# A change to a kernel

A Trainium2 kernel in Tile. Each change is traced through the code before it is run; then its result is given, and at the end why.

## The inputs

From the reference program:

~~~python
D_MODEL = 1024
BATCH = 1
SEQ = 512
DEPTH = 2
CHUNK = 64
N_MIXERS = 2
GLA_HEADS = 4
GLA_DK = D_MODEL // 2
GLA_DV = D_MODEL
GLA_DK_HEAD = GLA_DK // GLA_HEADS
GLA_DV_HEAD = GLA_DV // GLA_HEADS
GLA_GATE_RANK = 16
GLA_GATE_TAU = 16.0
GLA_IN_WIDTH = 2 * GLA_DK + 2 * GLA_DV + GLA_GATE_RANK
ATT_HEADS = 16
ATT_HEAD_DIM = D_MODEL // ATT_HEADS
LEFT_CHUNKS = 8
BAND = (LEFT_CHUNKS + 1) * CHUNK
MAX_REL = 128
N_REL = 2 * MAX_REL + 1
D_FF = 4 * D_MODEL
DEEPNORM_ALPHA = (2.0 * DEPTH) ** 0.25
DEEPNORM_BETA = (8.0 * DEPTH) ** -0.25
LN_EPS = 1e-5
RMS_EPS = 1e-6
NEG_INF = -1e30
N_GLA_LAYERS = (DEPTH + 1) // 2
N_ATT_LAYERS = DEPTH // 2
kernel_name = "hybrid_gla_chunkattn_deepnorm_adaln"
_drawn_inputs = setup_inputs
def setup_inputs(seed: int = 0) -> dict:
    key = jax.random.key(seed)
    ks = jax.random.split(key, 16)
    nrm = lambda k, shape, s: jax.random.normal(k, shape, jnp.float32) * s
    D = D_MODEL
    return {
        "x": nrm(ks[0], (BATCH, SEQ, D), 1.0),
        "c": nrm(ks[1], (BATCH, D), 1.0),
        "w_ada": nrm(ks[2], (DEPTH, D, 6 * D), 0.1 * D ** -0.5),
        "b_ada": nrm(ks[3], (DEPTH, 6 * D), 0.02),
        "ln_g": 1.0 + nrm(ks[4], (DEPTH, 2, D), 0.02),
        "ln_b": nrm(ks[5], (DEPTH, 2, D), 0.02),
        "gla_w_in": nrm(ks[6], (N_GLA_LAYERS, D, GLA_IN_WIDTH), D ** -0.5),
        "gla_w_gk2": nrm(ks[7], (N_GLA_LAYERS, GLA_GATE_RANK, GLA_DK), GLA_GATE_RANK ** -0.5),
        "gla_b_gk": nrm(ks[8], (N_GLA_LAYERS, GLA_DK), 0.1),
        "gla_g_norm": 1.0 + nrm(ks[9], (N_GLA_LAYERS, GLA_HEADS, GLA_DV_HEAD), 0.02),
        "gla_w_out": nrm(ks[10], (N_GLA_LAYERS, GLA_DV, D), DEEPNORM_BETA * GLA_DV ** -0.5),
        "att_w_in": nrm(ks[11], (N_ATT_LAYERS, D, 3 * D), D ** -0.5),
        "att_b_in": nrm(ks[12], (N_ATT_LAYERS, 3 * D), 0.02),
        "att_rel_bias": nrm(ks[13], (N_ATT_LAYERS, ATT_HEADS, N_REL), 0.2),
        "att_w_out": nrm(ks[14], (N_ATT_LAYERS, D, D), DEEPNORM_BETA * D ** -0.5),
        "ff_w1": nrm(jax.random.fold_in(ks[15], 0), (DEPTH, D, D_FF), D ** -0.5),
        "ff_w2": nrm(jax.random.fold_in(ks[15], 1), (DEPTH, D_FF, D), DEEPNORM_BETA * D_FF ** -0.5),
    }
def setup_inputs(seed=0):
    import zlib
    import numpy as np
    out = dict(_drawn_inputs(seed))
    spreads = {}
    factors = {'gla_b_gk': 6.713, 'gla_g_norm': 8.0, 'att_b_in': 7.867, 'att_rel_bias': 7.52}
    for name, (base, spread) in spreads.items():
        noise = np.random.default_rng([zlib.crc32(name.encode()), seed]).standard_normal(out[name].shape)
        drawn = base * np.exp(spread * noise) if base else spread * noise
        out[name] = __import__('jax').numpy.asarray(drawn.astype(out[name].dtype))
    for name, factor in factors.items():
        out[name] = (out[name] * factor).astype(out[name].dtype)
    return out
~~~

## The kernel

This version passes the check below. Parts that the changes do not touch are left out, as marked.

~~~python
from contextlib import ExitStack
import concourse.bass as bass
import concourse.tile as tile
import concourse.bass_isa as bass_isa
from concourse import mybir
from concourse.masks import make_identity
from concourse._compat import with_exitstack
F32 = mybir.dt.float32
F32R = mybir.dt.float32r
U32 = mybir.dt.uint32
AF = mybir.ActivationFunctionType
ALU = mybir.AluOpType
AX = mybir.AxisListType
P = 128
D = 1024
S = 512
KT = D // P
HT = S // 2
ALPHA = 4.0 ** 0.25
LN_EPS = 1e-5
RMS_EPS = 1e-6
NEG = -1e30
TAU = 16.0
C_ADA = 0
C_LNG = 96
C_LNB = 128
C_BGK = 160
C_GN = 164
C_BQ = 172
C_BK = 180
N_COL = 188
SH1, SC1, G1, SH2, SC2, G2 = range(6)
class InOrder:
    def __init__(self, tc, eng):
        self.tc, self.eng, self.prev = tc, eng, None
    def __getattr__(self, name):
        f = getattr(self.eng, name)
        def g(*a, **k):
            r = f(*a, **k)
            i = getattr(r, "ins", None)
            if i is not None:
                if self.prev is not None:
                    self.tc.add_manual_dep(i, self.prev.name,
                                           mybir.DependencyInfo(mybir.DependencyClass.NoSync, mybir.DependencyReason.DATA),
                                           reason="order")
                self.prev = i
            return r
        return g
@with_exitstack
def trunk(ctx, tc, xT, c, ada, cols, gk1, gk2, w_qk, w_v, w_g, w_go, a_qk, a_v, a_bv, a_tab,
          a_win, a_o, f1, f2, out):
    nc = tc.nc
    V, A, G, T = (InOrder(tc, e) for e in (nc.vector, nc.scalar, nc.gpsimd, nc.tensor))
    const = ctx.enter_context(tc.tile_pool(name="const", bufs=1))
    xpool = ctx.enter_context(tc.tile_pool(name="xpool", bufs=1))
    act = ctx.enter_context(tc.tile_pool(name="act", bufs=26))
    rawp = ctx.enter_context(tc.tile_pool(name="rawp", bufs=5))
    wp = ctx.enter_context(tc.tile_pool(name="wp", bufs=4))
    psp = ctx.enter_context(tc.tile_pool(name="psp", bufs=8, space=bass.MemoryType.PSUM))
    uid = [0]
    def nm(s):
        uid[0] += 1
        return f"{s}{uid[0]}"
    def bank():
        return psp.tile([P, S], F32, tag="ps", name=nm("ps"))
    def act_r():
        return act.tile([P, 2, S], F32R, tag="act", name=nm("ar"))
    def act_f():
        return act.tile([P, 2, S], F32, tag="act", name=nm("af"))
    def tt(eng, o, a, b, op):
        eng.tensor_tensor(out=o, in0=a, in1=b, op=op)
    def stt(o, a, s, b, op0, op1):
        V.scalar_tensor_tensor(out=o, in0=a, scalar=s, in1=b, op0=op0, op1=op1)
    def lo_of(eng, o, x, hi):
        return eng.tensor_tensor(out=o, in0=x, in1=hi.bitcast(F32), op=ALU.subtract)
    def mm3(ps, lhs, rhs, start, stop):
        T.matmul(ps, lhs[0], rhs[0], start=start, stop=False)
        T.matmul(ps, lhs[0], rhs[1], start=False, stop=False)
        T.matmul(ps, lhs[1], rhs[0], start=False, stop=stop)
    def tab_ln():
        A.preload_act_table_set("natural_log_exp_and_others")
    col = const.tile([P, N_COL], F32, name="col")
    csil = act.tile([P, D], F32, tag="act", name="csil")
    nc.sync.dma_start(out=csil, in_=c.to_broadcast([P, D]))
    A.activation(out=csil, in_=csil, func=AF.Silu)
    tab_ln()
    xs = [xpool.tile([P, S], F32, name=f"x{k}") for k in range(KT)]
    mods = const.tile([P, 2, 48], F32, name="mods")
    bq8 = const.tile([P, 8], F32, name="bq8")
    eps_rms = const.tile([P, 1], F32, name="eps_rms")
    ident = const.tile([P, P], F32, name="ident")
    ones_c = const.tile([P, P], F32, name="ones_c")
    ones_h = const.tile([P, P], F32, name="ones_h")
    def ada_unit(l, t, k):
        raw = rawp.tile([P, D], F32, tag="raw", name=nm("raw"))
        nc.sync.dma_start(out=raw, in_=ada[l, t * 8 + k])
        if (l, t, k) == (0, SH1, 0):
            nc.sync.dma_start(out=col, in_=cols)
            for ll in range(2):
                for ty in (SC1, G1, SC2, G2):
                    b = C_ADA + ll * 48 + ty * 8
                    G.tensor_scalar(out=col[:, b:b + 8], in0=col[:, b:b + 8], scalar1=1.0, scalar2=None, op0=ALU.add)
            G.tensor_scalar(out=bq8, in0=col[:, C_BQ:C_BQ + 8], scalar1=0.125, scalar2=None, op0=ALU.mult)
        if t == SC1 and l == 0:
            nc.sync.dma_start(out=xs[k], in_=xT[k * P:(k + 1) * P, :])
        i = t * 8 + k
        V.scalar_tensor_tensor(out=raw, in0=raw, scalar=1.0, in1=csil, op0=ALU.mult, op1=ALU.mult,
                               accum_out=mods[:, l, i:i + 1])
        tt(V, mods[:, l, i:i + 1], mods[:, l, i:i + 1], col[:, C_ADA + l * 48 + i:C_ADA + l * 48 + i + 1], ALU.add)
    def mod(l, t, k):
        return mods[:, l, t * 8 + k:t * 8 + k + 1]
    plan = []
    state = {"pos": 0, "look": 0}
    ready_w, ready_f = [], []
    def emit_unit():
        kind, what = plan[state["pos"]]
        state["pos"] += 1
        if kind == "a":
            ada_unit(*what)
            return
        raw = rawp.tile([P, D], F32, tag="raw", name=nm("raw"))
        nc.sync.dma_start(out=raw, in_=what)
        if kind in "ef":
            hi = act.tile([P, D], F32R, tag="act", name=nm("fhi"))
            lo = act.tile([P, D], F32R, tag="act", name=nm("flo"))
        else:
            hi = wp.tile([P, D], F32R, tag="whi", name=nm("whi"))
            lo = wp.tile([P, D], F32R, tag="wlo", name=nm("wlo"))
        if kind == "s":
            for q in range(2):
                A.copy(out=hi[:, q * S:(q + 1) * S], in_=raw[:, q * S:(q + 1) * S])
        else:
            A.copy(out=hi, in_=raw)
        lo_of(G if kind in "ps" else V, lo, raw, hi)
        (ready_f if kind == "f" else ready_w).append((hi, lo))
    def fill(n=None):
        n = state["look"] if n is None else n
        while len(ready_w) < n and state["pos"] < len(plan):
            emit_unit()
    later = []
    def next_w(f=True):
        for _ in range(2):
            if later:
                later.pop(0)()
        fill(1)
        r = ready_w.pop(0)
        if f:
            fill()
        return r
    def add_units(units, adas=(), per=1, kind="w"):
        adas = list(adas)
        for u in units:
            plan.append((kind, u))
            for _ in range(per):
                if adas:
                    plan.append(("a", adas.pop(0)))
        for a in adas:
            plan.append(("a", a))
    def add_out(units, fgs, adas=(), early=False, pool=0):
        adas = list(adas)
        for i, u in enumerate(units):
            if fgs and early and i > 3:
                plan.append(("f", fgs[i - 4]))
            plan.append(("e" if early and i < 4 else "p" if i < pool else "w", u))
            if fgs and not early and 1 < i < 6:
                plan.append(("f", fgs[i - 2]))
            if adas and i < 4:
                plan.append(("a", adas.pop(0)))
        for a in adas:
            plan.append(("a", a))
    def ada_list(l, *ts):
        return [(l, t, k) for t in ts for k in range(8)]
    for k in range(KT):
        plan.append(("a", (0, SH1, k)))
        plan.append(("a", (0, SC1, k)))
        plan.append(("s", w_qk[k]))
    add_units([w_v[k] for k in range(8)], ada_list(0, G1))
    add_units([w_g[k] for k in range(8)], ada_list(0, SC2, SH2), 2, kind="p")
    fg1 = lambda l: [f1[l, m] for m in range(4)]
    add_out([w_go[k] for k in range(8)], fg1(0), pool=2)
    def add_mlp(l, fgs, ad):
        ad = list(ad)
        for m in range(4, 8):
            plan.append(("w", f1[l, m]))
            plan.extend(("a", x) for x in ad[m - 4:m - 3])
        rest = [u for g in range(3) for u in [f2[l, g * 8 + m] for m in range(8)] + [f1[l, g * 8 + 8 + m] for m in range(8)]]
        add_units(rest, ad[4:])
        add_out([f2[l, 24 + m] for m in range(8)], fgs)
    add_mlp(0, [a_qk[0], a_qk[8], a_qk[1], a_qk[9]], ada_list(0, G2) + ada_list(1, SH1, SC1, G1, SC2, SH2, G2))
    add_units([a_v[k] for k in range(8)])
    for p in range(2, 8):
        add_units([a_qk[p], a_qk[8 + p]])
    add_out([a_o[k] for k in range(8)], fg1(1), early=True)
    add_mlp(1, [], [])
    def wk(w, k, n=P):
        return w[0][:, k * n:(k + 1) * n], w[1][:, k * n:(k + 1) * n]
    def uk(u, k, lo=0, hi=S):
        return u[k][:, 0, lo:hi], u[k][:, 1, lo:hi]
    def mtile(u, f=True):
        w = next_w(f)
        ps = bank()
        for k in range(KT):
            mm3(ps, wk(w, k), uk(u, k), k == 0, k == KT - 1)
        return ps
    def ln_cols(l, i, nxt):
# ... lines 206 to 209 left out
        if nxt is not None:
# ... lines 211 to 213 left out
            a1 = const.tile([P, 8], F32, name=nm("a1"))
            b1 = const.tile([P, 8], F32, name=nm("b1"))
            tt(G, a1, g, mS, ALU.mult)
            tt(G, b1, b, mS, ALU.mult)
            tt(G, b1, b1, mH, ALU.add)
            ag = const.tile([P, 8], F32, name=nm("ag"))
            ab = const.tile([P, 8], F32, name=nm("ab"))
            G.tensor_scalar(out=ag, in0=g, scalar1=ALPHA, scalar2=None, op0=ALU.mult)
            G.tensor_scalar(out=ab, in0=b, scalar1=ALPHA, scalar2=None, op0=ALU.mult)
            r.update(a=a1, b1=b1, ag=ag, ab=ab)
        return r
    cur = {}
    def boundary(src, l, gt, open_lnt, mk_cols, fg_evac, events=None, final=False):
        lnc = mk_cols()
        acc = act_f()
        accz, accq = acc[:, 0, :], acc[:, 1, :]
        shs = act_f()
        shift = shs[:, 0, :]
        nsq = [0]
        def sq_of(x, n):
            q = shs[:, 1, 0:n]
            if n < S:
                nsq[0] += 1
                q = shs[:, 1, (nsq[0] % 2) * HT:(nsq[0] % 2 + 1) * HT]
            A.activation(out=q, in_=x, func=AF.Square)
            return q
        pss, wts, left = {}, {}, {}
        def part(m, ks):
            if m not in pss:
                wts[m] = next_w(False)
                pss[m] = bank()
                left[m] = KT
            for k in ks:
                mm3(pss[m], wk(wts[m], k), uk(src, k), left[m] == KT, left[m] == 1)
                left[m] -= 1
        def ev(m):
            stt(xs[m], pss[m], mod(l, gt, m), xs[m], ALU.mult, ALU.add)
            if m == 1:
                tt(V, accz, xs[0], xs[1], ALU.add)
        def shift_mm():
            pm = bank()
            T.matmul(pm, ones_h, accz, start=True, stop=True)
            A.copy(out=shift, in_=pm)
            for j in (4, 5, 6, 7):
                tt(G, xs[j], xs[j], shift, ALU.subtract)
            for j in (0, 1):
                tt(V, xs[j], xs[j], shift, ALU.subtract)
        for e in (events or [(0, range(8)), (1, range(8)), (2, range(8)), "shift", (3, range(8))]):
            if e == "shift":
                shift_mm()
                continue
            if callable(e):
                e()
                continue
            part(*e)
            m = e[0]
            if left[m] == 0:
                ev(m)
                if m < 3:
                    fill(3)
        lnt = open_lnt()
        fill(4)
        ws = [next_w(False) for _ in range(4)]
        for m in (2, 3):
            tt(V, xs[m], xs[m], shift, ALU.subtract)
        tt(V, accz, xs[0], xs[1], ALU.add)
        A.activation(out=accq, in_=xs[0], func=AF.Square)
        tt(G, accq, accq, sq_of(xs[1], S), ALU.add)
        for m in (2, 3):
            tt(V, accz, accz, xs[m], ALU.add)
            tt(G, accq, accq, sq_of(xs[m], S), ALU.add)
        def half_mm(m, hf, ps, j):
            o = ps[:, j * HT:(j + 1) * HT]
            for k in range(KT):
                mm3(o, wk(ws[m - 4], k), uk(src, k, hf * HT, (hf + 1) * HT), k == 0, k == KT - 1)
        def half_ev(m, hf, ps, j):
            hs = slice(hf * HT, (hf + 1) * HT)
            xh = xs[m][:, hs]
            stt(xh, ps[:, j * HT:(j + 1) * HT], mod(l, gt, m), xh, ALU.mult, ALU.add)
            q = sq_of(xh, HT)
            tt(V, accz[:, hs], accz[:, hs], xh, ALU.add)
            tt(V if m == 7 or (final and hf and m > 5) else G, accq[:, hs], accq[:, hs], q, ALU.add)
        st = {}
        def tl(tag, bufs=2):
            return lnt.tile([P, HT], F32, tag=tag, bufs=bufs, name=nm(tag))
        def stats1(hf):
            hs = slice(hf * HT, (hf + 1) * HT)
            ps = bank()
            dm = ps[:, 0:HT]
            qm = ps[:, HT:S]
            T.matmul(dm, ones_c, accz[:, hs], start=True, stop=True)
            T.matmul(qm, ones_c, accq[:, hs], start=True, stop=True)
            d2 = tl("d2")
            A.activation(out=d2, in_=dm, func=AF.Square)
            mn = tl("mn", 1)
            A.copy(out=mn, in_=dm)
            tt(V, xs[0][:, hs], xs[0][:, hs], dm, ALU.subtract)
            ve = tl("ve", 1)
            stt(ve, qm, LN_EPS, d2, ALU.add, ALU.subtract)
            for k in (1, 3, 5, 7):
                tt(G, xs[k][:, hs], xs[k][:, hs], mn, ALU.subtract)
            ln = tl("d2")
            A.activation(out=ln, in_=ve, func=AF.Ln)
            y0 = tl("y0", 1)
            A.activation(out=y0, in_=ln, func=AF.Exp, scale=-0.5)
            for k in (2, 4):
                tt(V, xs[k][:, hs], xs[k][:, hs], dm, ALU.subtract)
            st[hf] = dm, ve, y0
        def stats2(hf):
            hs = slice(hf * HT, (hf + 1) * HT)
            dm, ve, y0 = st[hf]
            t = tl("d2")
            tt(V, t, y0, y0, ALU.mult)
            tt(V, xs[6][:, hs], xs[6][:, hs], dm, ALU.subtract)
            stt(t, t, -0.5, ve, ALU.mult, ALU.mult)
            y = tl("y")
            stt(y, t, 1.5, y0, ALU.add, ALU.mult)
            st[hf] = y
            for k in (1, 3, 5, 7):
                tt(G, xs[k][:, hs], xs[k][:, hs], y, ALU.mult)
        un = None if final else [act_r() for _ in range(KT)]
        us = {}
        def ap1(hf, p):
            ks = (2 * p, 2 * p + 1)
            hs = slice(hf * HT, (hf + 1) * HT)
            k = ks[0]
            tt(V, xs[k][:, hs], xs[k][:, hs], st[hf], ALU.mult)
            for k in ks:
                xh = xs[k][:, hs]
                a1, b1 = lnc["a"][:, k:k + 1], lnc["b1"][:, k:k + 1]
                us[k] = tl("u", 4)
                A.activation(out=un[k][:, 0, hs], in_=xh, func=AF.Identity, scale=a1, bias=b1)
                if k % 2:
                    V.tensor_scalar(out=us[k], in0=xh, scalar1=a1, scalar2=b1, op0=ALU.mult, op1=ALU.add)
                else:
                    A.activation(out=us[k], in_=xh, func=AF.Identity, scale=a1, bias=b1)
        def ap2(hf, p):
            hs = slice(hf * HT, (hf + 1) * HT)
            for k in (2 * p, 2 * p + 1):
                lo_of(V, un[k][:, 1, hs], us[k], un[k][:, 0, hs])
        def out_tile(hf, k, dve):
            hs = slice(hf * HT, (hf + 1) * HT)
            g, b = lnc["g"][:, k:k + 1], lnc["b"][:, k:k + 1]
            if k % 2 == 0:
                tt(V, xs[k][:, hs], xs[k][:, hs], st[hf], ALU.mult)
            o = tl("u", 4)
            if dve:
                V.tensor_scalar(out=o, in0=xs[k][:, hs], scalar1=g, scalar2=b, op0=ALU.mult, op1=ALU.add)
            else:
                A.activation(out=o, in_=xs[k][:, hs], func=AF.Identity, scale=g, bias=b)
            nc.sync.dma_start(out=out[k * P:(k + 1) * P, hs], in_=o)
        pa = {}
        for m in range(4, 8):
            pa[m] = bank()
            half_mm(m, 0, pa[m], 0)
            half_ev(m, 0, pa[m], 0)
        pb = {m: bank() for m in range(4, 8)}
        half_mm(4, 1, pb[4], 0)
        stats1(0)
        stats2(0)
        half_ev(4, 1, pb[4], 0)
        half_mm(5, 1, pb[5], 0)
        if final:
            order = (0, 1, 2, 4, 3, 6, 5, 7)
            for m in (5, 6, 7):
                if m > 5:
# ... lines 380 to 399 left out
        half_ev(7, 1, pb[7], 0)
        fw = [ready_f.pop(0) for _ in range(4)]
        def fg(hf, pf, ks):
            for k in ks:
                for i in range(4):
                    mm3(pf[i // 2][:, (i % 2) * HT:(i % 2 + 1) * HT], wk(fw[i], k), uk(un, k, hf * HT, (hf + 1) * HT),
                        k == 0 and i % 2 == 0, k == KT - 1 and i % 2 == 1)
        fa = [bank(), bank()]
        fg(0, fa, (0, 1))
# ... lines 409 to 421 left out
        for hf, pf in ((0, fa), (1, fb)):
            fill(1 + hf)
            rest = None
            for i in range(4):
                nxt = fg_evac(i, pf[i // 2][:, (i % 2) * HT:(i % 2 + 1) * HT], hf * HT, (hf + 1) * HT, True)
                if rest:
                    rest()
                rest = nxt
            rest()
        for k in range(KT):
            later.append(lambda k=k: A.activation(out=xs[k], in_=xs[k], func=AF.Identity, scale=lnc["ag"][:, k:k + 1],
                                                  bias=lnc["ab"][:, k:k + 1]))
        return un
    def gla():
        es = ExitStack()
        gc = es.enter_context(tc.tile_pool(name="gc", bufs=1))
        gt = es.enter_context(tc.tile_pool(name="gt", bufs=2))
        gk2_sb = gc.tile([48, S], F32, name="gk2_sb")
        gk_raw = gc.tile([P, KT, 16], F32, name="gk_raw")
        gk_sb = gc.tile([48, S], F32, name="gk_sb")
        rmask = gc.tile([P, S], F32, name="rmask")
        sel = gc.tile([P, S], F32, name="sel")
        at = [gc.tile([P, S], F32, name=f"at{i}") for i in range(2)]
        u = [act_r() for _ in range(KT)]
        pss = [bank() for _ in range(8)]
        for k in range(KT):
            w = next_w()
            A.activation(out=u[k][:, 0, :], in_=xs[k], func=AF.Identity, scale=mod(0, SC1, k), bias=mod(0, SH1, k))
            uf = gt.tile([P, S], F32, tag="t1", name=nm("uf"))
            V.tensor_scalar(out=uf, in0=xs[k], scalar1=mod(0, SC1, k), scalar2=mod(0, SH1, k), op0=ALU.mult, op1=ALU.add)
            lo_of(V, u[k][:, 1, :], uf, u[k][:, 0, :])
            for m in range(8):
# ... lines 454 to 458 left out
            if k == 1:
# ... lines 460 to 463 left out
                gk_t = wp.tile([P, D], F32R, tag="whi", name="gk_w")
# ... lines 465 to 491 left out
        A.copy(out=gk_sb, in_=pg[0:48, :])
# ... lines 493 to 497 left out
        def prep(h):
# ... lines 499 to 501 left out
            e = gt.tile([P, S], F32, tag="t1", name=nm("e"))
            A.activation(out=e, in_=pz, func=AF.Abs, bias=bcol)
            L = gt.tile([P, S], F32, tag="t2", name=nm("L"))
# ... lines 505 to 508 left out
            cum = gt.tile([P, 4, P], F32, tag="t3", name=nm("cum"))
            cumf = cum.rearrange("p b t -> p (b t)")
            V.tensor_tensor_scan(out=cumf, data0=rmask, data1=L, initial=0.0, op0=ALU.mult, op1=ALU.add)
            M = gt.tile([P, 4, P], F32, tag="t2", name=nm("M"))
            Mf = M.rearrange("p b t -> p (b t)")
            tt(V, M, cum, cum[:, :, 63:64].to_broadcast([P, 4, P]), ALU.subtract)
            dd = gc.tile([P, 3], F32, name=nm("dec"))
            tt(V, dd, M[:, 0:3, 127:128].rearrange("p a b -> p (a b)"),
               cum[:, 1:4, 63:64].rearrange("p a b -> p (a b)"), ALU.add)
            e1 = gt.tile([P, S], F32, tag="t1", name=nm("e1"))
            e2 = gt.tile([P, S], F32, tag="t3", name=nm("e2"))
# ... lines 520 to 530 left out
        def s1(h):
# ... lines 532 to 547 left out
            kt = gt.tile([P, 3 * P], F32, tag="kt", bufs=2, name=nm("kt"))
# ... lines 549 to 568 left out
        def s3a(h):
# ... lines 570 to 572 left out
            for d in range(2):
# ... lines 574 to 580 left out
                s = gt.tile([P, S], F32, tag="t1", name=nm("s"))
# ... lines 582 to 584 left out
            sqa = gt.tile([P, S], F32, tag="t3", name=nm("sqa"))
            tt(V, sqa, sq[0], sq[1], ALU.add)
            sqs[h] = sqa
        def s3b(h):
            ofs[h] = act_f()
            for d in range(2):
                c0 = C_GN + h * 2 + d
                stt(ofs[h][:, d, :], pos_[h][d], col[:, c0:c0 + 1], ys[h], ALU.mult, ALU.mult)
        o, ys, ofs = [], {}, {}
        def s4a(h):
            pm = bank()
            T.matmul(pm, ones_h, sqs[h], start=True, stop=True)
            y0 = gt.tile([P, S], F32, tag="y0", name=nm("y0"))
            A.activation(out=y0, in_=pm, func=AF.Ln, bias=eps_rms)
            A.activation(out=y0, in_=y0, func=AF.Exp, scale=-0.5)
            ve = gt.tile([P, S], F32, tag="t2", name=nm("ve"))
            V.tensor_scalar(out=ve, in0=pm, scalar1=RMS_EPS, scalar2=None, op0=ALU.add)
            t = gt.tile([P, S], F32, tag="t1", name=nm("t"))
            tt(V, t, y0, y0, ALU.mult)
            stt(t, t, -0.5, ve, ALU.mult, ALU.mult)
            stt(y0, t, 1.5, y0, ALU.add, ALU.mult)
            ys[h] = y0
        def s4b(h):
            rr = [act_r(), act_r()]
            for d in range(2):
                tt(V, sgs[h][:, d, :], sgs[h][:, d, :], ofs[h][:, d, :], ALU.mult)
                A.copy(out=rr[d][:, 0, :], in_=sgs[h][:, d, :])
            for d in range(2):
                lo_of(V, rr[d][:, 1, :], sgs[h][:, d, :], rr[d][:, 0, :])
            o.extend(rr)
        gps = {}
        def gmm(m):
            if m % 2 == 0:
                sgs[m // 2] = act_f()
            gps[m] = mtile(u, m < 6)
        def silu(m):
            A.activation(out=sgs[m // 2][:, m % 2, :], in_=gps[m], func=AF.Silu)
        def vpass(n, hooks):
            pv = [bank() for _ in range(4)]
# ... lines 624 to 630 left out
            for i in range(4):
                if i % 2:
                    V.tensor_copy(v[i][:, n, :], pv[i])
                else:
                    A.copy(out=v[i][:, n, :], in_=pv[i])
        nop = lambda: None
        vpass(0, [lambda: prep(0), lambda: prep(1), nop, nop])
        vpass(1, [lambda: prep(2), lambda: prep(3), lambda: s1(0), lambda: s1(1)])
        seq = {0: [lambda: silu(0), lambda: s2(0)],
               1: [lambda: silu(1), lambda: s3a(0), lambda: s2(1)],
               2: [lambda: silu(2), lambda: s1(2), lambda: s3a(1)],
               3: [lambda: silu(3), lambda: s2(2), lambda: s1(3), tab_ln, lambda: s4a(0), lambda: s4a(1), lambda: s3b(0), lambda: s3b(1)],
               4: [lambda: silu(4), lambda: s2(3), lambda: s3a(2), lambda: s4b(0)],
               5: [lambda: silu(5), lambda: s3a(3), lambda: s4b(1)],
               6: [tab_ln, lambda: s4a(2), lambda: s3b(2), lambda: s4a(3), lambda: fill(3), lambda: s4b(2), lambda: s3b(3), lambda: silu(6)],
               7: [lambda: silu(7), lambda: s4b(3), tab_ln]}
        for m in range(8):
            gmm(m)
            for f in seq[m]:
                f()
        ev = [(0, range(4)), (1, range(4)), (0, (4, 5)), (1, (4, 5)), (0, (6, 7)), (1, (6, 7)), (2, range(8)), (3, range(4)), "shift", (3, range(4, 8))]
        return o, ev, es
    qs, ks = [None] * 8, [None] * 8
    def hi_lo(t, f, h0, h1):
        A.copy(out=t[:, 0, h0:h1], in_=f[:, h0:h1])
        lo_of(V, t[:, 1, h0:h1], f[:, h0:h1], t[:, 0, h0:h1])
    def evac_qk(p, is_k, ps, h0, h1, split=False):
        lst = ks if is_k else qs
        if lst[p] is None:
            lst[p] = act_r()
        t = lst[p]
        f = cur["tmp"].tile([P, S], F32, tag="h32", bufs=2, name=nm("f"))
        if is_k:
            b, sc = col[:, C_BK + p:C_BK + p + 1], 1.0
        else:
            b, sc = bq8[:, p:p + 1], 0.125
        A.activation(out=f[:, h0:h1], in_=ps, func=AF.Identity, scale=sc, bias=b)
        if split:
            return lambda: hi_lo(t, f, h0, h1)
        hi_lo(t, f, h0, h1)
    def att(u):
        es = ExitStack()
        ac = es.enter_context(tc.tile_pool(name="ac", bufs=1))
        ab_ = es.enter_context(tc.tile_pool(name="ab", bufs=2))
        cur["tmp"] = ab_
        vt = [ac.tile([P, 8, 192], F32, name=f"vt{i}") for i in range(4)]
        for i in range(4):
            G.memset(vt[i][:, :, 64:128], 1.0)
        tab_c = ac.tile([P, 16], F32, name="tab_c")
        nc.sync.dma_start(out=tab_c, in_=a_tab.to_broadcast([P, 16]))
        ng = ac.tile([P, 16], F32, name="ng")
        G.tensor_scalar(out=ng, in0=tab_c, scalar1=-1.0, scalar2=None, op0=ALU.mult)
        sab = {}
        def s_pre(h):
            sA, sB = act_f(), act_f()
            b = sB[:, 0, 256:S]
            nc.sync.dma_start(out=b, in_=a_win[h])
            G.memset(b[64:128, 0:64], NEG)
            sab[h] = sA, sB, b
        W = [S, 384, 256, P]
        st, mbs, sps = {}, {}, {}
        def s_mm(h):
            p, r0 = h // 2, (h % 2) * 64
            rows = slice(r0, r0 + 64)
            q, k = qs[p], ks[p]
            pss = [bank()[:, 0:S], bank()[:, 0:384]]
            pl = bank()
            pss += [pl[:, 0:256], pl[:, 256:S]]
            for j in range(4):
                ps = pss[j]
                n = max(W[j], 256)
                mm3(ps[:, 0:n], (k[rows, 0, j * P:(j + 1) * P], k[rows, 1, j * P:(j + 1) * P]),
                    (q[rows, 0, S - n:S], q[rows, 1, S - n:S]), True, True)
            sps[h] = pss
        def s_a(h):
            sA, sB, b = sab[h]
            sAf = sA.rearrange("p a b -> p (a b)")
            s = [sAf[:, 0:S], sAf[:, S:S + 384], sB[:, 0, 0:256], sAf[:, S + 384:2 * S]]
            for j in range(4):
                ps = sps[h][j]
                off = max(W[j], 256) - W[j]
                nb = min(W[j], 256)
                stt(s[j][:, 0:nb], ps[:, off:off + nb], ng[:, h:h + 1], b[:, 0:nb], ALU.add, ALU.add)
                if W[j] > 256:
                    A.copy(out=s[j][:, 256:W[j]], in_=ps[:, 256:W[j]])
            mx = sB[:, 1, :]
            V.tensor_copy(mx[:, 0:P], s[0][:, 0:P])
            tt(V, mx[:, P:S], s[0][:, P:S], s[1], ALU.max)
            tt(V, mx[:, 256:S], mx[:, 256:S], s[2], ALU.max)
            tt(V, mx[:, 384:S], mx[:, 384:S], s[3], ALU.max)
            mb = ab_.tile([P, S], F32, tag="mb", name=nm("mb"))
            G.partition_all_reduce(mb, mx, P, bass_isa.ReduceOp.max)
            tt(G, s[0], s[0], mb, ALU.subtract)
            st[h] = (s, sAf)
            mbs[h] = mb
        def s_b(h):
            s_b1(h)
            s_b2(h)
        def s_b1(h):
            s, sAf = st[h]
            mb = mbs[h]
            tt(V, s[1], s[1], mb[:, P:S], ALU.subtract)
            tt(V, s[2], s[2], mb[:, 256:S], ALU.subtract)
            tt(V, s[3], s[3], mb[:, 384:S], ALU.subtract)
        def s_b2(h):
            s, sAf = st[h]
            A.activation(out=sAf, in_=sAf, func=AF.Exp)
            A.activation(out=s[2], in_=s[2], func=AF.Exp)
        def pv(h):
            p = h // 2
            c0 = (h % 2) * 64
            ps = bank()
            s = st[h][0]
            for j in range(4):
                T.matmul(ps[:, j * P:S], vt[j][:, p, c0:c0 + P], s[j], start=(j == 0), stop=(j == 3))
            return ps
        o = []
        fin = {}
        def fin1(p, pa, pb):
            s = ab_.tile([P, S], F32, tag="h32", name=nm("s"))
            A.copy(out=s[0:64, :], in_=pa[64:128, :])
            A.copy(out=s[64:128, :], in_=pb[0:64, :])
            y = ab_.tile([P, S], F32, tag="mb", name=nm("y"))
            A.activation(out=y, in_=s, func=AF.Ln)
            A.activation(out=y, in_=y, func=AF.Exp, scale=-1.0)
            fin[p] = s, y, pa, pb
        def fin2(p):
            s, y, pa, pb = fin[p]
            tt(V, s, s, y, ALU.mult)
            V.tensor_scalar(out=s, in0=s, scalar1=-1.0, scalar2=2.0, op0=ALU.mult, op1=ALU.add)
            tt(V, y, y, s, ALU.mult)
            tt(V, s[0:64, :], pa[0:64, :], y[0:64, :], ALU.mult)
            tt(V, s[64:128, :], pb[64:128, :], y[64:128, :], ALU.mult)
        def fin3(p):
            s = fin[p][0]
            r = act_r()
            A.copy(out=r[:, 0, :], in_=s)
            lo_of(V, r[:, 1, :], s, r[:, 0, :])
            o.append(r)
        def finish(p, pa, pb):
            fin1(p, pa, pb)
            fin2(p)
            fin3(p)
        bv = act_f()
        nc.sync.dma_start(out=bv.rearrange("p a b -> p (a b)"), in_=a_bv.to_broadcast([P, D]))
        def vpass(n, hooks):
# ... lines 777 to 784 left out
            for i in range(4):
                ov = vt[i][:, n * 4:(n + 1) * 4, :].rearrange("p a (b c) -> p a b c", c=64)[:, :, 0:3:2, :]
                tt(V, ov, pvb[i].rearrange("p (a b c) -> p a b c", b=2, c=64),
                   bv[:, n, :].rearrange("p (a b c) -> p a b c", b=2, c=64), ALU.add)
        def both(*fs):
            def f():
                for x in fs:
                    x()
            return f
        nop = lambda: None
        s_pre(0)
        s_pre(1)
        vpass(0, [nop, nop, lambda: s_mm(0), lambda: s_a(0)])
        vpass(1, [lambda: s_mm(1), both(lambda: s_b(0), lambda: s_a(1)), nop, nop])
        prev = None
        for p in range(6):
            pq = mtile(u, False)
            s_pre(2 * p + 2)
            s_pre(2 * p + 3)
            if prev:
                fin1(*prev)
                fin2(p - 1)
            s_b1(2 * p + 1)
            s_mm(2 * p + 2)
            evac_qk(p + 2, 0, pq, 0, S)
            if prev:
                fin3(p - 1)
            s_a(2 * p + 2)
            s_b2(2 * p + 1)
            if p < 5:
                fill(2)
            pk = mtile(u, False)
            s_mm(2 * p + 3)
            evac_qk(p + 2, 1, pk, 0, S)
            s_a(2 * p + 3)
            s_b1(2 * p + 2)
            s_b2(2 * p + 2)
            fill(2)
            prev = (p, pv(2 * p), pv(2 * p + 1))
        s_pre(14)
        s_pre(15)
        hold = {}
        def e_pv(h):
            def f():
                hold[h] = pv(h)
            return f
        def t1():
            s_mm(14)
            fin1(*prev)
            fin2(5)
            s_b1(13)
            s_a(14)
            fin3(5)
            s_b2(13)
            fill(3)
        def t2():
            s_mm(15)
            s_b1(14)
            s_a(15)
            s_b2(14)
        ev = [t1, (0, range(5)), t2, e_pv(12), e_pv(13), lambda: fill(3), lambda: fin1(6, hold[12], hold[13]), lambda: fin2(6),
              lambda: fin3(6), lambda: s_b(15), (1, range(6)), (0, (5,)), (2, range(6)),
              e_pv(14), e_pv(15), lambda: finish(7, hold[14], hold[15]), lambda: fill(2), (3, range(7)),
              (0, (6, 7)), (1, (6, 7)), (2, (6, 7)), (3, (7,)), "shift"]
        return o, ev, es
    def mlp_fns():
        hs = []
        def evac_h(i, ps, h0, h1, split=False):
            if i == len(hs):
                hs.append(act_r())
            h = hs[i]
            f = cur["tmp"].tile([P, S], F32, tag="h32", bufs=2, name=nm("h32"))
            r = cur["tmp"].tile([P, S], F32, tag="r32", bufs=2, name=nm("r32"))
            A.activation(out=r[:, h0:h1], in_=ps, func=AF.Relu)
            tt(V, f[:, h0:h1], r[:, h0:h1], r[:, h0:h1], ALU.mult)
            if split:
                return lambda: hi_lo(h, f, h0, h1)
            hi_lo(h, f, h0, h1)
        def run(u, l):
            for g in range(4):
                for m in range(8):
                    if g or m >= 4:
                        evac_h(g * 8 + m, mtile(u), 0, S)
                cur = hs[g * 8:g * 8 + 8]
                if g < 3:
                    for m in range(8):
                        ps = mtile(cur)
                        stt(xs[m], ps, mod(l, G2, m), xs[m], ALU.mult, ALU.add)
            return hs[24:]
        return evac_h, run
    def opener(es, n):
        def f():
            if es is not None:
                es.close()
            e = ExitStack()
            cur["es"] = e
            cur["tmp"] = e.enter_context(tc.tile_pool(name=f"lnt{n}", bufs=1))
            return cur["tmp"]
        return f
    def same():
        return cur["tmp"]
    o, ev, es = gla()
    evac_h, run = mlp_fns()
    u = boundary(o, 0, G1, opener(es, 0), lambda: ln_cols(0, 0, (0, SH2, SC2)), evac_h, ev)
    hs = run(u, 0)
    u = boundary(hs, 0, G2, same, lambda: ln_cols(0, 1, (1, SH1, SC1)),
                 lambda i, ps, h0, h1, split: evac_qk(i // 2, i % 2, ps, h0, h1, split))
    cur["es"].close()
    o, ev, es = att(u)
    evac_h, run = mlp_fns()
    u = boundary(o, 1, G1, opener(es, 1), lambda: ln_cols(1, 0, (1, SH2, SC2)), evac_h, ev)
    hs = run(u, 1)
    boundary(hs, 1, G2, same, lambda: ln_cols(1, 1, None), None, final=True)
    cur["es"].close()
def kernel(**inputs):
    import numpy as np
    import concourse.bacc as bacc
    from concourse.bass_utils import run_bass_kernel_spmd
    a = {k: np.asarray(v) for k, v in inputs.items()}
    cont = np.ascontiguousarray
    def mt(w):
        k, m = w.shape
        return w.reshape(k // (8 * P), 8, P, m // P, P).transpose(0, 3, 2, 1, 4).reshape(-1, P, 8 * P)
    def half(w):
        return w.reshape(4, 2, P, 2, S).transpose(3, 0, 2, 1, 4).reshape(8, P, 2 * S)
    colsT = lambda v: v.reshape(-1, P).T
    gw = a["gla_w_in"][0]
    aw = a["att_w_in"][0]
    tab = a["att_rel_bias"][0]
    idx = np.clip(np.arange(256)[None, :] - np.arange(P)[:, None], -128, 128) + 128
    d = {
        "xT": a["x"][0].T,
        "c": a["c"],
        "ada": a["w_ada"].transpose(0, 2, 1).reshape(2, 48, P, D),
        "cols": np.concatenate([colsT(a["b_ada"]), colsT(a["ln_g"]), colsT(a["ln_b"]), colsT(a["gla_b_gk"]),
                                colsT(a["gla_g_norm"]), colsT(a["att_b_in"][0, :2 * D])], axis=1),
        "gk1": gw[:, 3072:].reshape(8, P, 16).transpose(1, 0, 2),
        "gk2": a["gla_w_gk2"][0],
        "w_qk": gw[:, :D].reshape(8, P, D),
        "w_v": half(gw[:, D:2 * D]),
        "w_g": mt(gw[:, 2 * D:3 * D]),
        "w_go": mt(a["gla_w_out"][0]),
        "a_qk": mt(aw[:, :2 * D]),
        "a_v": half(aw[:, 2 * D:]),
        "a_bv": a["att_b_in"][:, 2 * D:],
        "a_tab": tab[:, 256][None, :],
        "a_win": tab[:, idx],
        "a_o": mt(a["att_w_out"][0]),
        "f1": np.stack([mt(w) for w in a["ff_w1"]]),
        "f2": np.stack([mt(w) for w in a["ff_w2"]]),
    }
    d = {k: cont(v) for k, v in d.items()}
    nc = bacc.Bacc("TRN2", target_bir_lowering=False, num_devices=1)
    args = [nc.dram_tensor(k, v.shape, mybir.dt.from_np(v.dtype), kind="ExternalInput").ap() for k, v in d.items()]
    args.append(nc.dram_tensor("out", (D, S), F32, kind="ExternalOutput").ap())
    with tile.TileContext(nc) as tc:
# ... lines 941 to 944 left out
~~~

## The check

Each version is built for the chip and then run in the instruction-level simulator with its race detector on. The run must end, and the outputs must be finite and agree with the reference within bounds. A version can fail by a data race, a semaphore race, a deadlock, NaN or inf, wrong values, a read of memory that it has not written, or a refusal by the build. The simulator fills memory that was never written with NaN and refuses most reads of bytes that still belong to an earlier tile. Tile gives a tile its slot at its first write; tiles of one tag take their slots in the order in which the code first writes them, while other ready work may be reordered; a deadlock over slots is found when the kernel is built.

## Change 1, to the kernel above

~~~diff
--- before.py
+++ after.py
@@ -154,8 +154,6 @@
             for _ in range(per):
                 if adas:
                     plan.append(("a", adas.pop(0)))
-        for a in adas:
-            plan.append(("a", a))
     def add_out(units, fgs, adas=(), early=False, pool=0):
         adas = list(adas)
         for i, u in enumerate(units):
@@ -182,16 +180,15 @@
         ad = list(ad)
         for m in range(4, 8):
             plan.append(("w", f1[l, m]))
-            plan.extend(("a", x) for x in ad[m - 4:m - 3])
         rest = [u for g in range(3) for u in [f2[l, g * 8 + m] for m in range(8)] + [f1[l, g * 8 + 8 + m] for m in range(8)]]
-        add_units(rest, ad[4:])
+        add_units(rest, ad)
         add_out([f2[l, 24 + m] for m in range(8)], fgs)
-    add_mlp(0, [a_qk[0], a_qk[8], a_qk[1], a_qk[9]], ada_list(0, G2) + ada_list(1, SH1, SC1, G1, SC2, SH2, G2))
+    add_mlp(0, [a_qk[0], a_qk[8], a_qk[1], a_qk[9]], ada_list(0, G2) + ada_list(1, SH1, SC1, G1, SC2, SH2))
     add_units([a_v[k] for k in range(8)])
     for p in range(2, 8):
         add_units([a_qk[p], a_qk[8 + p]])
     add_out([a_o[k] for k in range(8)], fg1(1), early=True)
-    add_mlp(1, [], [])
+    add_mlp(1, [], ada_list(1, G2))
     def wk(w, k, n=P):
         return w[0][:, k * n:(k + 1) * n], w[1][:, k * n:(k + 1) * n]
     def uk(u, k, lo=0, hi=S):
@@ -811,8 +808,7 @@
                 fin3(p - 1)
             s_a(2 * p + 2)
             s_b2(2 * p + 1)
-            if p < 5:
-                fill(2)
+            fill(2)
             pk = mtile(u, False)
             s_mm(2 * p + 3)
             evac_qk(p + 2, 1, pk, 0, S)
@@ -830,22 +826,29 @@
             return f
         def t1():
             s_mm(14)
+            s_a(14)
+            s_b1(13)
+            s_b2(13)
+        def t2():
+            s_mm(15)
+            s_a(15)
             fin1(*prev)
             fin2(5)
-            s_b1(13)
-            s_a(14)
             fin3(5)
-            s_b2(13)
+        def t3():
+            e_pv(12)()
+            e_pv(13)()
             fill(3)
-        def t2():
-            s_mm(15)
             s_b1(14)
-            s_a(15)
             s_b2(14)
-        ev = [t1, (0, range(5)), t2, e_pv(12), e_pv(13), lambda: fill(3), lambda: fin1(6, hold[12], hold[13]), lambda: fin2(6),
-              lambda: fin3(6), lambda: s_b(15), (1, range(6)), (0, (5,)), (2, range(6)),
-              e_pv(14), e_pv(15), lambda: finish(7, hold[14], hold[15]), lambda: fill(2), (3, range(7)),
-              (0, (6, 7)), (1, (6, 7)), (2, (6, 7)), (3, (7,)), "shift"]
+        def t4():
+            fin1(6, hold[12], hold[13])
+            fin2(6)
+            fin3(6)
+            s_b(15)
+        ev = [t1, (0, range(3)), t2, (0, (3, 4)), t3, (1, range(5)), t4, (0, (5,)), (1, (5,)), lambda: fill(3), (2, range(6)),
+              e_pv(14), (0, (6,)), (1, (6,)), (2, (6,)), e_pv(15), lambda: finish(7, hold[14], hold[15]), (3, range(7)),
+              (0, (7,)), (1, (7,)), (2, (7,)), (3, (7,)), "shift"]
         return o, ev, es
     def mlp_fns():
         hs = []
~~~

### Trace

**Step 1. The diff by hunk.**
- `add_units` drops its trailing loop over leftover `adas`.
- `add_mlp` drops the modulation units beside f1[4..7] and passes all of `ad` to `add_units`. Layer 1's G2 units move to the second `add_mlp`. This touches `mods`, `raw` and `csil` (tag "act").
- `if p < 5:` goes, so `fill(2)` also runs at p = 5. This touches plan kind "e", which takes two "act" tiles per unit.
- `t1`, `t2`, `ev` become `t1`..`t4` and a new `ev`. This touches PSUM tag "ps", tags "mb" and "h32" of pool `ab`, tag "act", the list `o` and the dict `hold`.

**Step 2. Are any modulation units lost without the trailing loop?**
- w_v has 8 units and 8 adas at `per=1`. w_g has 8 units and 16 adas at `per=2`.
- In `add_mlp(0, ...)`, `rest` has 3 * (8 + 8) = 48 units. The list is 8 (G2 of layer 0) + 5 * 8 = 48.
- In `add_mlp(1, ...)` there are 8 adas for 48 units.

None is left over, and the removed trailing loop would have been empty with these lists.

**Step 3. Is each G2 column written before `stt(xs[m], ps, mod(l, G2, m), ...)` reads it?** The plan is now f2[0], a(G2,0), f2[1], a(G2,1), and so on. `mtile` pops f2[m] through `next_w`, whose trailing `fill()` runs until `state["look"]` weights are ready. If that count is at least 1, f2[m+1] has been emitted and a(G2,m) with it, before the `stt`. The assignment of `look` after its initial 0 is in left-out lines, so the case of 0 cannot be settled here. The `f` argument of `mtile` has a purpose only if `look` is raised.

**Step 4. Does the longer life of `csil` fill the 26 "act" slots?** `csil` is now read until MLP 1, so it stays live through attention. The tightest place is the new `fill(2)` at p = 5, after `s_a(12)` and `s_b2(11)`:
- `u`: 8, read by the `pk` `mtile` still to come.
- Heads 10 and 11: sA and sB each, 4, until `pv`. Head 12: 2. Head 13: sB only, 1.
- Pair 6 q and k: 2. Pair 7 q: 1.
- `o[0..4]`: 5. `csil`: 1.

That is 24. The plan's next unit is ("e", a_o[0]), with hi and lo: 26 of 26. It fits exactly. Then `pk` ends `u` (minus 8) and `s_mm(13)` ends pair 6 (minus 2), before ks[7] and sA13 are added.

Later at p = 5 the count is 18 with ks[7] and sA13, then 20 with a_o[1], 16 after `pv(10)` and `pv(11)`, and 18 after `s_pre(14)` and `s_pre(15)`. In the new `t1`, sA14 makes 19.

**Step 5. Are the `o` indices in `ev` present when used?** After the loop `o` holds 0..4. `(0, range(3))` and `(0, (3, 4))` use 0..4. `t2` appends o[5] in `fin3(5)`, before `(0, (5,))`. `t4` appends o[6], before `(0, (6,))`. `finish(7, ...)` appends o[7], before `(0, (7,))`. `hold[12]` is read inside `t4`, after `t3` set it. Each of m = 0..3 totals eight k values, and first use is in the order 0, 1, 2, 3, which matches a_o[0..3]. The indices hold.

**Step 6. PSUM banks, 8 slots.** `prev` holds 2. `s_mm(14)` adds 3 (5), and `s_a(14)` frees them (2). `(0, range(3))` adds one (3). `s_mm(15)` adds 3 (6), and `s_a(15)` frees them. `fin2(5)` frees the 2. `t3` adds 2, and pss[1] makes 4. The count stays under 8.

**Step 7. Tag "mb" of pool `ab`.** The pool is `tc.tile_pool(name="ab", bufs=2)`, and neither user of the tag gives a `bufs`:
- `mb = ab_.tile([P, S], F32, tag="mb", ...)` in `s_a`.
- `y = ab_.tile([P, S], F32, tag="mb", ...)` in `fin1`.

So two slots serve both. A head's `mb` is last read in `s_b1(h)` by three VectorE subtracts (GpSimd reads it earlier, for s[0]). A `y` is last read in `fin2`.

A middle trip, p = 3: `fin1` for pair 2 writes y while mb7 is live (2). `fin2(2)` ends y and `s_b1(7)` ends mb7. `s_a(8)` takes one slot and `s_a(9)` the second (2). `s_b1(8)` then ends mb8. Two slots suffice.

At the end of p = 5, `s_b1(12)` has ended mb12, and only mb13 is live.

**Step 8. The same tag through the new `t1` and `t2`.**
- `t1`: `s_a(14)` writes mb14, with mb13 live: 2. `s_b1(13)` ends mb13: 1.
- `(0, range(3))`: no "mb" tile.
- `t2`: `s_a(15)` writes mb15, with mb14 live: 2. `s_b1(14)` has not run, because it is now in `t3`.
- `t2`: `fin1(*prev)` first writes y with `A.activation(out=y, in_=s, func=AF.Ln)`: a third live tile.

**Step 9. Can either slot come free before that write?**
- mb14 is read by `tt(V, s[1], s[1], mb[:, P:S], ALU.subtract)` and its two companions in `s_b1(14)`, in `t3`.
- mb15 is read in `s_b(15)`, in `t4`.

V is an `InOrder` wrapper: each VectorE instruction gets an edge from the one before it. `fin2(5)` comes before both on VectorE, and its first instruction, `tt(V, s, s, y, ALU.mult)`, reads y.

The cycle is: y's Ln needs a slot, the slot needs `s_b1(14)` on VectorE, that follows `fin2(5)` on VectorE, and `fin2(5)` needs y.

Could y go first, ahead of mb15? Tiles of one tag are first written in code order, and mb15 (`G.partition_all_reduce` in `s_a(15)`) precedes y in the code. Could another engine release mb14? The GpSimd subtract is only one reader, and the VectorE reads remain. No reordering breaks the cycle.

**Step 10. Tag "h32", two slots, for completeness.** evac's `f` tiles of pair 7 are finished by `hi_lo` in p = 5. `fin1`'s `s` is one tile at a time: pair 5 is read to the end by `fin3(5)` in `t2`, and pair 6 comes only in `t4`. This tag closes.

**Step 11. Weighing.** The plan, the indices, the PSUM count and the "act" slots hold on the printed lines, the last with no slot to spare. The one matter left open is the value of `look`. The "mb" cycle is certain on every schedule, and it is met while the kernel is built, before any value could be computed. The forecast is that the build finds a deadlock over the slots of "mb", at `fin1(*prev)` in the new `t2`.

Verdict before the run: it deadlocks (chance of passing: 2 in 100).

### Result

The version deadlocked.

~~~text
DeadlockException: Deadlock detected!
Tile raw1124_6887 (needed by I-6888, InstDMACopy from kernel.py::122) is waiting for a slot of tag 'raw' of pool 'rawp' (bufs=5); all of that tag's slots are held by raw1098_6733, raw1101_6739, raw1108_6791, raw1111_6797, raw1121_6881.
Tile y1094_6706 (needed by I-6707, InstActivation from kernel.py::39) is waiting for a slot of tag 'mb' of pool 'ab' (bufs=2); all of that tag's slots are held by mb1087_6657, mb1092_6700.
If the tiles on a line above must be live at the same time, raise bufs= for their tag or give some of them another tag.
  line 943, in kernel: with tile.TileContext(nc) as tc:
~~~

## Trying a fix

Step 9 found this cycle. The message's y1094 is pair 5's y in `t2`; the two 'mb' holders, mb1087 and mb1092, are mb14 and mb15. The raw1124 line is the weight lookahead stalled behind it. The repair must put `s_b1(14)` ahead of `fin2(5)` on VectorE.

~~~diff
--- before.py
+++ after.py
@@ -833,4 +833,5 @@
             s_mm(15)
             s_a(15)
+            s_b1(14)
             fin1(*prev)
             fin2(5)
@@ -840,5 +841,4 @@
             e_pv(13)()
             fill(3)
-            s_b1(14)
             s_b2(14)
         def t4():
~~~

With `s_b1(14)` before `fin1(*prev)`, mb14 ends before y is needed, leaving mb15 and y in two slots; `t4` repeats that pair. The exponentials stay in `t3`. PSUM peaks at 6. "act" touches 26 at p = 5, then falls. Later the boundary holds `csil` beside `o`, `un` and the four "f" pairs, as the first boundary already does. That and the unseen `look` are the remaining risks, both small. Chance of passing: 88 in 100.

The patched version passed the check.

The pass confirms the order and, for the patched version, that the "act" slots suffice with `csil` live; the PSUM peak of 6 was not measured and holds only for attention's closing events, since `gla()` itself takes eight banks at once. The patch cures the fault and gives up only the place of three subtracts, now before pair 5's finish. It is not the only repair, as the word "must" above suggests: with `fin1(*prev)` and `fin2(5)` ahead of `s_a(15)`, y would share the two slots with mb14 alone and end before mb15 needs one. It was not run on a chip. No other place shows the slip.

## Why change 1 failed

What decides is that a tile waiting for a slot cannot get it if the reads that free the slot stand, on an order-chained engine, behind a reader of that same tile. The rule comes from `bufs=2` and the `InOrder` edges. The passing kernel was protected because `fin1`, `fin2` and `s_b1(13)` came before `s_a(14)`, and `s_b1(14)` before `s_a(15)`.

On a chip. The build stops while the instructions are being ordered, so no program exists and nothing reaches a chip.

The trace in hindsight. The forecast before the first run was right, and steps 8 and 9 decided it.

Step 3 left `look` open, and the stop at build time could not settle it. The patched version keeps the same unit order and passes, so the G2 columns were written in time there. Its pass also agrees with the counts of steps 4, 6 and 10 beyond the point of the stop. The raw wait was not foreseen in the trace. It is absent once the order is mended, which fits a consequence of the same cycle.

To carry over. When a change reorders calls that share a pool tag, count the live tiles at each first write. Where they exceed the slots, check whether the reads that free the held slots depend on the tile that is waiting, through data or through the order of an engine; here they come later on VectorE than a reader of it.
